# A change to a kernel

A Trainium2 kernel in raw Bass. Each change is traced through the code before it is run; then its result is given, and at the end why.

## The inputs

From the reference program:

~~~python
D_MODEL = 2048
BATCH = 1
SEQ = 512
DEPTH = 1
HEAD_DIM = 128
N_Q_HEADS = 8
N_KV_HEADS = 2
GQA_GROUP = N_Q_HEADS // N_KV_HEADS
ATTN_WIDTH = N_Q_HEADS * HEAD_DIM
KV_WIDTH = N_KV_HEADS * HEAD_DIM
WINDOW = 128
BLOCK = 128
N_BUCKETS = 32
MAX_DISTANCE = 128
HY_WIDTH = D_MODEL - ATTN_WIDTH
HY_ORDER = 2
SHORT_CONV = 3
POS_BANDS = 16
POS_EMB = 1 + 2 * POS_BANDS
FILTER_HIDDEN = 64
FAST_DECAY_PCT = 0.3
SLOW_DECAY_PCT = 1.5
DECAY_TARGET = 1e-2
MIX_WIDTH = ATTN_WIDTH + HY_WIDTH
IN_COLS = ATTN_WIDTH + 2 * KV_WIDTH + (HY_ORDER + 1) * HY_WIDTH
NORM_GROUP = 128
N_KEYS = 128
N_EXPERTS = N_KEYS * N_KEYS
PEER_HEADS = 8
PEER_QDIM = 256
PEER_QHALF = PEER_QDIM // 2
PEER_TOPK = 16
PEER_CHUNK = 128
NEG = -1e30
kernel_name = "hymba_swa_hyena_peer_deepnorm"
_drawn_inputs = setup_inputs
def setup_inputs(seed: int = 0) -> dict:
    key = jax.random.key(seed)
    ks = iter(jax.random.split(key, 40))
    beta = (8.0 * DEPTH) ** (-0.25)
    def nrm(shape, scale):
        return jax.random.normal(next(ks), shape, jnp.float32) * scale
    L = DEPTH
    return {
        "x": nrm((BATCH, SEQ, D_MODEL), 1.0),
        "ln0_g": 1.0 + nrm((D_MODEL,), 0.02),
        "ln0_b": nrm((D_MODEL,), 0.02),
        "rel_bias": nrm((N_BUCKETS, N_Q_HEADS), 0.5),
        "w_in": nrm((L, D_MODEL, IN_COLS), D_MODEL ** -0.5),
        "sink": nrm((L, N_Q_HEADS), 0.5),
        "conv_w": nrm((L, SHORT_CONV, (HY_ORDER + 1) * HY_WIDTH), 0.6),
        "conv_b": nrm((L, (HY_ORDER + 1) * HY_WIDTH), 0.02),
        "f_w1": nrm((L, POS_EMB, FILTER_HIDDEN), POS_EMB ** -0.5),
        "f_b1": nrm((L, FILTER_HIDDEN), 0.1),
        "f_freq1": 1.0 + nrm((L, FILTER_HIDDEN), 0.1),
        "f_w2": nrm((L, FILTER_HIDDEN, FILTER_HIDDEN), FILTER_HIDDEN ** -0.5),
        "f_b2": nrm((L, FILTER_HIDDEN), 0.1),
        "f_freq2": 1.0 + nrm((L, FILTER_HIDDEN), 0.1),
        "f_w3": nrm((L, FILTER_HIDDEN, HY_ORDER * 2 * HY_WIDTH), FILTER_HIDDEN ** -0.5),
        "hy_bias": nrm((L, HY_ORDER, HY_WIDTH), 0.1),
        "mix_norm_g": 1.0 + nrm((L, MIX_WIDTH), 0.02),
        "w_out": nrm((L, MIX_WIDTH, D_MODEL), beta * MIX_WIDTH ** -0.5),
        "ln1_g": 1.0 + nrm((L, D_MODEL), 0.02),
        "ln1_b": nrm((L, D_MODEL), 0.02),
        "peer_wq": nrm((L, D_MODEL, PEER_HEADS * PEER_QDIM), D_MODEL ** -0.5),
        "peer_subkeys": nrm((L, 2, N_KEYS, PEER_QHALF), PEER_QHALF ** -0.5),
        "peer_u": nrm((L, N_EXPERTS, D_MODEL), D_MODEL ** -0.5),
        "peer_v": nrm((L, N_EXPERTS, D_MODEL), beta),
        "ln2_g": 1.0 + nrm((L, D_MODEL), 0.02),
        "ln2_b": nrm((L, D_MODEL), 0.02),
    }
def setup_inputs(seed=0):
    import zlib
    import numpy as np
    out = dict(_drawn_inputs(seed))
    spreads = {}
    factors = {'sink': 64.0, 'ln2_g': 8.071, 'ln2_b': 7.757}
    for name, (base, spread) in spreads.items():
        noise = np.random.default_rng([zlib.crc32(name.encode()), seed]).standard_normal(out[name].shape)
        drawn = base * np.exp(spread * noise) if base else spread * noise
        out[name] = __import__('jax').numpy.asarray(drawn.astype(out[name].dtype))
    for name, factor in factors.items():
        out[name] = (out[name] * factor).astype(out[name].dtype)
    return out
~~~

## The kernel

This version passes the check below. Parts that the changes do not touch are left out, as marked.

~~~python
import math
from contextlib import ExitStack
import numpy as np
import concourse.bass as bass
from concourse import mybir
F32 = mybir.dt.float32
F32R = mybir.dt.float32r
U32 = mybir.dt.uint32
ALU = mybir.AluOpType
ACT = mybir.ActivationFunctionType
AX_X = mybir.AxisListType.X
P = 128
D = 2048
T = 512
KC = D // P
TT = T // P
NQ, NKV = 8, 2
HY = 1024
HC = HY // P
IN_BLOCKS = NQ + 2 * NKV + 3 * HC
NFILT = 64
FB = 2 * T // P
PH, TOPK, NKEYS = 8, 16, 128
PAIRS = PH * TOPK
HALF = 1024
WB = 2 * HALF
RAW = 4
GROUPS = 32
GC = 4
GT = 64
# ... lines 31 to 37 left out
class Scope(ExitStack):
    def __init__(self, nc, at, prefix=""):
        super().__init__()
        self.prefix = prefix
        self.nc, self.at, self.base = nc, at, -(-nc.sbuf_base // 64) * 64
    def sb(self, name, shape, dt=F32):
        tile = self.nc.alloc_sbuf_tensor_at(self.prefix + name, shape, dt, offset=self.base + self.at)
        self.at += -(-4 * math.prod(shape[1:]) // 64) * 64
        assert self.base + self.at <= self.nc.sbuf_usable_end, name
# ... lines 47 to 49 left out
    def sem(self, name):
        sem = self.enter_context(self.nc.semaphore(self.prefix + name))
        self.callback(self.nc.sync.sem_clear, sem)
        return sem
def load_first_pieces(sp, raw, raw_landed, weights):
    for i in range(RAW):
        sp.dma_start(raw[:, i, :], weights[i // 2, :, i % 2, :]).then_inc(raw_landed[i], 16)
def split_product(pe, out, pairs, first, last):
    n = 3 * len(pairs)
    i = 0
    for s_hi, s_lo, m_hi, m_lo in pairs:
        for a, b in ((s_hi, m_hi), (s_hi, m_lo), (s_lo, m_hi)):
# ... lines 62 to 69 stand in the diff
        stats = s.sb(f"{name}_stats", [P, TT, 4, 6])
        minus_mean = s.sb(f"{name}_minus_mean", [P, TT])
        mv = s.sb(f"{name}_meanvar", [P, TT, 2])
        std = s.sb(f"{name}_std", [P, TT])
# ... lines 74 to 79 left out
        var_ready = s.sem(f"{name}_var_ready")
        std_ready = s.sem(f"{name}_std_ready")
        centred = s.sem(f"{name}_centred")
        y_ready = s.sem(f"{name}_y_ready")
# ... lines 84 to 90 stand in the diff
            sp.dma_start(gb[:, :], gain.partition_broadcast(P)).then_inc(params_landed, 16)
            sp.dma_start(bb[:, :], bias.partition_broadcast(P)).then_inc(params_landed, 16)
            if ahead is not None:
                load_first_pieces(sp, *ahead)
            if store is not None:
# ... lines 96 to 102 stand in the diff
            def link(ins):
                links[0] += 1
                ins.then_inc(chain, 1)
                dve.wait_ge(chain, links[0])
            dve.memset(eps[:, :], 1e-5).then_inc(eps_set, 1)
            def statistics(t):
                if x_landed is not None:
                    dve.wait_ge(x_landed[t], 16)
                for q in range(4):
                    ins = dve.bn_stats(stats[:, t, q, :], X[:, t, q * 512:(q + 1) * 512])
                link(ins)
                link(dve.bn_aggr(mv[:, t, :], stats[:, t, :, :]))
                dve.tensor_scalar(minus_mean[:, t:t + 1], mv[:, t, 0:1], -1.0, None, ALU.mult).then_inc(var_ready, 1)
            def normalise(t):
# ... lines 117 to 121 left out
                link(dve.scalar_tensor_tensor(X[:, t, :], X[:, t, :], rstd[:, t:t + 1], gb[:, :], ALU.mult, ALU.mult))
                dve.tensor_tensor(X[:, t, :], X[:, t, :], bb[:, :], ALU.add).then_inc(y_ready, 1)
            def low_parts(t):
                for q in range(4):
                    dve.wait_ge(hi_ready, 4 * t + q + 1)
                    hi = split[0][:, 4 * q:4 * q + 4, t * P:(t + 1) * P].bitcast(F32)
                    dve.tensor_tensor(split[1][:, 4 * q:4 * q + 4, t * P:(t + 1) * P],
# ... lines 129 to 131 left out
            for t in range(TT):
# ... lines 133 to 135 left out
                if split is not None and t >= 1:
                    low_parts(t - 1)
            if split is not None:
                low_parts(TT - 1)
        def high_parts(act, t):
            for q in range(4):
                act.wait_ge(bank_turned, 4 * t + q + 1)
                act.activation(split[0][:, 4 * q:4 * q + 4, t * P:(t + 1) * P],
                               turned[:, q, :].rearrange("p (k t) -> p k t", k=4), ACT.Copy).then_inc(hi_ready, 1)
            if alpha_after:
                act.activation(X[:, t, :], X[:, t, :], ACT.Copy, scale=ALPHA)
        @block.scalar
        def _(act):
            act.wait_ge(eps_set, 1)
            for t in range(TT):
                act.wait_ge(var_ready, t + 1)
                act.activation(std[:, t:t + 1], mv[:, t, 1:2], ACT.Sqrt, bias=eps[:, :]).then_inc(std_ready, 1)
                act.activation(X[:, t, :], X[:, t, :], ACT.Identity, bias=minus_mean[:, t:t + 1]).then_inc(centred, 1)
                if split is not None and t >= 1:
                    high_parts(act, t - 1)
            if split is not None:
                high_parts(act, TT - 1)
        if split is not None:
            @block.tensor
            def _(pe):
                for t in range(TT):
                    pe.wait_ge(y_ready, t + 1)
                    for q in range(4):
                        if t >= 1:
                            pe.wait_ge(lo_ready, 4 * (t - 1) + q + 1)
                        for k in range(4):
# ... lines 167 to 173 stand in the diff
        acc = s.ps(f"{name}_acc", [P, 2, 512])
        hi_ready = s.sem(f"{name}_hi_ready")
        lo_ready = s.sem(f"{name}_lo_ready")
        block_done = s.sem(f"{name}_block_done")
        bank_free = s.sem(f"{name}_bank_free")
        n_groups = n_blocks // 4
        block = s.enter_context(nc.Block())
        @block.sync
        def _(sp):
            def load(g, i):
                sp.dma_start(raw[:, i % RAW, :], weights[g * 4 + i // 2, :, i % 2, :]).then_inc(raw_landed[i % RAW], 16)
            with sp.Fori(0, n_groups - 1) as g:
                for i in range(8):
                    sp.wait_ge(lo_ready, g * 8 + (i + 1))
                    load(g, i + RAW)
            for i in range(8 - RAW):
                sp.wait_ge(lo_ready, (n_groups - 1) * 8 + i + 1)
                load(n_groups - 1, i + RAW)
        @block.scalar
        def _(act):
            def high(g, j):
                for i in (2 * j, 2 * j + 1):
                    act.wait_ge(raw_landed[i % RAW], g * 32 + 16 * (i // RAW + 1))
                    act.activation(w_hi[:, j % 2, (i % 2) * HALF:(i % 2 + 1) * HALF], raw[:, i % RAW, :],
# ... lines 198 to 201 left out
                    act.activation(out[:, g * 4 + j, :], acc[:, j % 2, :], ACT.Copy).then_inc(bank_free, 1)
                    if j + 2 < nexts:
                        high(g, j + 2)
# ... lines 205 to 210 stand in the diff
        @block.vector
        def _(dve):
            with dve.Fori(0, n_groups) as g:
                for i in range(8):
                    dve.wait_ge(hi_ready, g * 8 + (i + 1))
                    at = (i // 2) % 2, slice((i % 2) * HALF, (i % 2 + 1) * HALF)
                    dve.tensor_tensor(w_lo[:, at[0], at[1]], raw[:, i % RAW, :], w_hi[:, at[0], at[1]].bitcast(F32),
                                      ALU.subtract).then_inc(lo_ready, 1)
        @block.tensor
        def _(pe):
            with pe.Fori(0, n_groups) as g:
                for j in range(4):
                    pe.wait_ge(lo_ready, g * 8 + (2 * j + 2))
                    pe.wait_ge(bank_free, g * 4 + (j + 1))
                    pairs = [(w_hi[:, j % 2, k * P:(k + 1) * P], w_lo[:, j % 2, k * P:(k + 1) * P],
                              x_hi[:, k, :], x_lo[:, k, :]) for k in range(KC)]
                    split_product(pe, acc[:, j % 2, :], pairs, True, True).then_inc(block_done, 1)
def opening_stage(nc, at, x_landed, a, X0, ident, ones, hidden, bias):
    with Scope(nc, at) as s:
# ... lines 230 to 237 left out
        cols = s.sb("filter_cols", [NFILT, 4])
# ... lines 239 to 253 left out
        block = s.enter_context(nc.Block())
        @block.sync
        def _(sp):
# ... lines 257 to 262 left out
            for i, col in enumerate((a["f_b1"], a["f_freq1"], a["f_b2"], a["f_freq2"])):
                sp.dma_start(cols[:, i:i + 1], col).then_inc(landed, 16)
            sp.dma_start(ident[:, :], a["ident"]).then_inc(constants_landed, 16)
# ... lines 266 to 268 left out
            sp.dma_start(bias_rows, rows[:, :].unsqueeze(1).to_broadcast([NQ, P, 512])).then_inc(rows_out, 16)
            sp.wait_ge(rows_out, 16)
            sp.dma_start(bias[:, :, :], bass.AP(bias_rows.tensor, P - 1, [[511, P], [P * 512, NQ], [1, 384]])
# ... lines 272 to 275 left out
        def _(pe):
            pe.wait_ge(tables, 48)
            pe.matmul(rows_acc[0:NQ, :], rb[:, :], onehot[:, :], start=True, stop=True).then_inc(rows_ps, 1)
            pe.wait_ge(landed, 16 * 7)
            pe.matmul(acc[0:NFILT, 0, :], w1s[:, :], z[:, :], start=True, stop=True).then_inc(summed, 1)
            pe.wait_ge(sines, 1)
            pe.matmul(acc[0:NFILT, 1, :], w2s[:, :], hidden[:, :], start=True, stop=True).then_inc(summed, 1)
        @block.vector
        def _(dve):
            links = [0]
            def link(ins):
                links[0] += 1
                ins.then_inc(chain, 1)
# ... lines 289 to 293 left out
            for i in range(2):
                dve.wait_ge(summed, i + 1)
                link(dve.tensor_scalar(arg[:, :], acc[0:NFILT, i, :], cols[:, 2 * i:2 * i + 1],
                                       cols[:, 2 * i + 1:2 * i + 2], ALU.add, ALU.mult))
                link(dve.tensor_scalar(turns[:, :], arg[:, :], 0.5 / math.pi, ROUND_MAGIC, ALU.mult, ALU.add))
                link(dve.tensor_scalar(turns[:, :], turns[:, :], ROUND_MAGIC, None, ALU.subtract))
                link(dve.scalar_tensor_tensor(arg[:, :], turns[:, :], -TWO_PI_HI, arg[:, :], ALU.mult, ALU.add))
                link(dve.scalar_tensor_tensor(arg[:, :], turns[:, :], -TWO_PI_LO, arg[:, :], ALU.mult, ALU.add))
# ... lines 302 to 304 left out
        def _(act):
            for t in range(TT):
                act.dma_start(X0[:, t, :], a["x"][t * P:(t + 1) * P, :]).then_inc(x_landed[t], 16)
            for i in range(2):
                act.wait_ge(reduced, i + 1)
                act.activation(hidden[:, :], arg[:, :], ACT.Sin).then_inc(sines, 1)
def attention_stage(nc, at, low_at, proj, mixT, ident, bias, sink, v_tok, x1_tok, taps_dram, tap_bias_dram):
    first = NQ + 2 * NKV
    with Scope(nc, at) as s, Scope(nc, low_at) as s2:
# ... lines 314 to 348 left out
        block = s.enter_context(nc.Block())
        SCALE = 1.0 / math.sqrt(P)
        TILES = [(n, kb) for n in range(TT) for kb in range(max(0, n - 1), min(TT, n + 2))]
        KEYS = [(P, 384), (0, 384), (0, 384), (0, 256)]
        PLACE = [(0, 0), (1, 0), (2, 0), (0, 256)]
        def scores(n):
            bank, at = PLACE[n]
# ... lines 356 to 359 left out
        def _(sp):
            sp.dma_start(taps[:, :, :], taps_dram).then_inc(tables, 16)
            sp.dma_start(tap_bias[:, :], tap_bias_dram).then_inc(tables, 16)
            sp.dma_start(sink_sb[:, :], sink.partition_broadcast(P)).then_inc(tables, 16)
# ... lines 364 to 413 left out
        def _(dve):
            links = [0]
            def link(ins):
                links[0] += 1
                ins.then_inc(chain, 1)
                dve.wait_ge(chain, links[0])
            def side_taps(j):
                src, dst = proj[:, first + j, :], target(j)
                dve.wait_ge(centre, j + 1)
                dve.scalar_tensor_tensor(dst[:, 1:T], src[:, 0:T - 1], taps[:, j, 0:1], dst[:, 1:T],
                                         ALU.mult, ALU.add).then_inc(left, 1)
                dve.wait_ge(left, j + 1)
                dve.scalar_tensor_tensor(dst[:, 0:T - 1], src[:, 1:T], taps[:, j, 2:3], dst[:, 0:T - 1],
                                         ALU.mult, ALU.add).then_inc(done, 1)
# ... lines 428 to 435 left out
            for i in range(NQ + 1):
                if i < NQ:
# ... lines 438 to 446 left out
                    dve.tensor_scalar(nm[:, b, :], m[:, b, :], sink_sb[:, i:i + 1], -1.0, ALU.max,
                                      ALU.mult).then_inc(max_ready, 1)
# ... lines 449 to 461 left out
        def _(act):
            act.wait_ge(tables, 48)
            def centre_tap(j):
# ... lines 465 to 468 left out
                act.activation(target(j), proj[:, first + j, :], ACT.Identity, scale=taps[:, j, 1:2],
                               bias=tap_bias[:, j:j + 1]).then_inc(centre, 1)
# ... lines 471 to 477 left out
            for i in range(NQ + 2):
                if i < NQ:
# ... lines 480 to 488 left out
                    act.activation(es[:, b, :], nm[:, b, :], ACT.Exp, bias=sink_sb[:, i:i + 1]).then_inc(exps, 1)
# ... lines 490 to 504 left out
def long_conv_stage(nc, at, o, proj, z_tok, x1_tok, mixT, hidden, idft, dft_dram, idft_dram, decay_dram, w3_dram,
                    hy_bias_dram, ones):
    first = NQ + 2 * NKV
    with Scope(nc, at, f"order{o}_") as s:
# ... lines 509 to 539 left out
        block = s.enter_context(nc.Block())
        def cols(c):
# ... lines 542 to 547 left out
        def _(sp):
            sp.dma_start(w3, w3_dram[:, o * 2048:(o + 1) * 2048]).then_inc(first_landed, 16)
            sp.dma_start(decay, decay_dram).then_inc(first_landed, 16)
            sp.dma_start(bias_row[:, :], hy_bias_dram[o:o + 1, :]).then_inc(first_landed, 16)
            if o == 0:
                sp.dma_start(dft, dft_dram).then_inc(dft_landed, 16)
                sp.dma_start(idft[:, :, :], idft_dram).then_inc(idft_landed, 16)
# ... lines 555 to 620 left out
        def _(dve):
            links = [0]
            def link(ins):
                links[0] += 1
                ins.then_inc(chain, 1)
                dve.wait_ge(chain, links[0])
            dve.wait_ge(first_landed, 16 * 3)
            for i, (t, d, c) in enumerate(JOBS):
                dve.wait_ge(h_ready, i + 1)
                dst = taps_f if d == 0 else taps_b
                dve.tensor_tensor(dst[:, t, cols(c)], acc[:, i % 4, :], decay[:, t, cols(c)],
                                  ALU.mult).then_inc(h_decayed, 1)
# ... lines 633 to 661 left out
            for i in range(8):
                dve.wait_ge(t_ready, i + 1)
                if o == 0:
                    c, t = i // 4, i % 4
                    ins = dve.tensor_tensor(z_tok[:, t, cols(c)], acc[:, i % 4, :], x1_tok[:, t, cols(c)], ALU.mult)
                else:
                    ins = dve.tensor_tensor(mixT[:, 8 + i, :], acc[:, i % 4, :], proj[:, first + i, :], ALU.mult)
                ins.then_inc(t_read, 1)
        @block.gpsimd
        def _(pool):
            for i in range(8):
                c, j = i // 4, i % 4
                pool.wait_ge(k_read, i + 1)
                nc.gpsimd.tensor_tensor(product(j, c), product(j, c), work[:, 0, :], ALU.subtract)
                nc.gpsimd.tensor_tensor(product(4 + j, c), product(4 + j, c), work[:, 1, :],
                                        ALU.add).then_inc(y_ready, 1)
        @block.scalar
        def _(act):
            for i, (t, d, c) in enumerate(JOBS):
                act.wait_ge(h_decayed, i + 1)
                if i >= 2:
                    act.wait_ge(abs_used, i - 1)
                src = taps_f if d == 0 else taps_b
                act.activation(work[:, i % 2, :], src[:, t, cols(c)], ACT.Abs).then_inc(abs_ready, 1)
            for i in range(2 * FB):
                act.wait_ge(u_ready, i + 1)
                act.activation(usp[:, i // 2, cols(i % 2)], acc[:, i % 4, :], ACT.Copy).then_inc(u_kept, 1)
def group_norm_stage(nc, at, mixT, mix_hi, mix_lo, gain_dram, group_rows_dram, group_cols_dram, ahead):
    with Scope(nc, at) as s:
        gain = s.sb("group_gain", [P, KC])
# ... lines 692 to 708 left out
        block = s.enter_context(nc.Block())
        @block.sync
        def _(sp):
            sp.dma_start(gain[:, :], gain_dram).then_inc(landed, 16)
            sp.dma_start(group_rows[:, :, :], group_rows_dram).then_inc(landed, 16)
            sp.dma_start(group_cols[:, :, :], group_cols_dram).then_inc(landed, 16)
            load_first_pieces(sp, *ahead)
        @block.scalar
        def _(act):
            for i in range(KC):
                if i >= 4:
                    act.wait_ge(summed, i - 3)
                act.activation(sq[:, i % 4, :], mixT[:, i, :], ACT.Square).then_inc(squared, 1)
            act.wait_ge(summed, KC)
            act.wait_ge(inverted, 1)
            act.activation(rms[:, :], sums[0:KC, :], ACT.Sqrt, bias=eps[:, :], scale=1.0 / P).then_inc(rooted, 1)
            for i in range(KC):
                act.wait_ge(normed, i + 1)
                act.activation(mix_hi[:, i, :], scaled[:, i, :], ACT.Copy).then_inc(high, 1)
        @block.tensor
        def _(pe):
            pe.wait_ge(landed, 16 * 3)
            for i in range(KC):
                pe.wait_ge(squared, i + 1)
                pe.matmul(sums[0:KC, :], group_rows[:, i, :], sq[:, i % 4, :], start=i == 0,
                          stop=i == KC - 1).then_inc(summed, 1)
            pe.wait_ge(inverted, 2)
            for i in range(KC):
                if i >= 4:
                    pe.wait_ge(normed, i - 3)
                pe.matmul(back[:, i % 4, :], group_cols[:, i, :], rms[:, :], start=True, stop=True).then_inc(spread, 1)
        @block.vector
        def _(dve):
# ... lines 742 to 749 left out
            for i in range(KC + 2):
                if i < KC:
                    dve.wait_ge(spread, i + 1)
                    dve.tensor_tensor(scaled[:, i, :], scaled[:, i, :], back[:, i % 4, :], ALU.mult).then_inc(normed, 1)
# ... lines 754 to 757 left out
def output_stage(nc, at, raw, raw_landed, X, x_dram, weights, mix_hi, mix_lo):
    with Scope(nc, at) as s:
# ... lines 760 to 762 left out
        x_landed = s.sem("wo_x_landed")
# ... lines 764 to 768 left out
        block = s.enter_context(nc.Block())
        @block.sync
        def _(sp):
            def load(g, i):
                sp.dma_start(raw[:, i % RAW, :], weights[g * 4 + i // 2, :, i % 2, :]).then_inc(raw_landed[i % RAW], 16)
            with sp.Fori(0, SLICES - 1) as g:
                for i in range(8):
                    sp.wait_ge(lo_ready, g * 8 + (i + 1))
                    load(g, i + RAW)
            for i in range(8 - RAW):
                sp.wait_ge(lo_ready, (SLICES - 1) * 8 + i + 1)
                load(SLICES - 1, i + RAW)
        @block.scalar
        def _(act):
            def high(g, j):
                for i in (2 * j, 2 * j + 1):
                    act.wait_ge(raw_landed[i % RAW], g * 32 + 16 * (i // RAW + 1))
# ... lines 786 to 792 left out
            act.dma_start(X[:, :, :], x_dram.rearrange("(t p) d -> p t d", p=P)).then_inc(x_landed, 16)
# ... lines 794 to 798 left out
        def add(dve, g):
            dve.wait_ge(x_landed, 16)
# ... lines 801 to 806 left out
        def _(dve):
            def low(g, i):
                dve.wait_ge(hi_ready, g * 8 + (i + 1))
                at = (i // 2) % 2, slice((i % 2) * HALF, (i % 2 + 1) * HALF)
                dve.tensor_tensor(w_lo[:, at[0], at[1]], raw[:, i % RAW, :], w_hi[:, at[0], at[1]].bitcast(F32),
                                  ALU.subtract).then_inc(lo_ready, 1)
            for i in range(4):
                low(0, i)
            for g in range(SLICES):
                for i in range(4, 12 if g + 1 < SLICES else 8):
                    if i == 10:
                        add(dve, g)
                    low(g, i)
                if g + 1 == SLICES:
                    add(dve, g)
        @block.tensor
        def _(pe):
            for g in range(SLICES):
                for j in range(4):
                    pe.wait_ge(lo_ready, g * 8 + 2 * j + 2)
                    for t in range(TT):
                        if j == 0 and g >= 2:
                            pe.wait_ge(bank_free, 4 * (g - 2) + t + 1)
                        rows = slice(t * P, (t + 1) * P)
                        pairs = [(mix_hi[:, 4 * j + k, rows], mix_lo[:, 4 * j + k, rows],
                                  w_hi[:, j % 2, k * 512:(k + 1) * 512], w_lo[:, j % 2, k * 512:(k + 1) * 512])
                                 for k in range(4)]
                        mm = split_product(pe, acc[:, (g % 2) * 4 + t, :], pairs, j == 0, j == 3)
                    mm.then_inc(block_done, 1)
def routing_stage(nc, at, raw, raw_landed, weights, x_hi, x_lo, subkeys, iotas, ident, i1T, i2T, gT):
    with Scope(nc, at) as s:
# ... lines 838 to 842 left out
        S = s.sb("key_scores", [P, 4, TT, NKEYS])
# ... lines 844 to 872 left out
        block = s.enter_context(nc.Block())
        @block.sync
        def _(sp):
            def load(g, i):
                sp.dma_start(raw[:, i % RAW, :], weights[g * 4 + i // 2, :, i % 2, :]).then_inc(raw_landed[i % RAW], 16)
            sp.dma_start(keysT[:, :, :], subkeys.rearrange("s d k -> d s k")).then_inc(landed, 16)
            sp.dma_start(iota16[:, :], iotas[:, 0:TOPK]).then_inc(landed, 16)
            with sp.Fori(0, N - 1) as g:
                for i in range(8):
                    sp.wait_ge(lo_ready, g * 8 + (i + 1))
                    load(g, i + RAW)
            for i in range(8 - RAW):
                sp.wait_ge(lo_ready, (N - 1) * 8 + i + 1)
                load(N - 1, i + RAW)
        @block.tensor
        def _(pe):
# ... lines 889 to 907 left out
            for x in range(3):
                for t in range(TT):
                    mm = pe.transpose(turn_acc[:, x, t * P:(t + 1) * P], picks[:, x, t, :], ident[:, :])
                mm.then_inc(turned, 1)
        @block.scalar
        def _(act):
            def high(g, j):
                for i in (2 * j, 2 * j + 1):
                    act.wait_ge(raw_landed[i % RAW], g * 32 + 16 * (i // RAW + 1))
                    act.activation(w_hi[:, j % 2, (i % 2) * HALF:(i % 2 + 1) * HALF], raw[:, i % RAW, :],
# ... lines 918 to 932 left out
            act.sem_inc(q_ready, 2)
            act.sem_inc(kept, 2)
# ... lines 935 to 943 left out
        def _(pool):
            with pool.Fori(0, N) as g:
                for i in range(8):
                    pool.wait_ge(hi_ready, g * 8 + (i + 1))
                    at = (i // 2) % 2, slice((i % 2) * HALF, (i % 2 + 1) * HALF)
                    nc.gpsimd.tensor_tensor(w_lo[:, at[0], at[1]], raw[:, i % RAW, :],
                                            w_hi[:, at[0], at[1]].bitcast(F32), ALU.subtract).then_inc(lo_ready, 1)
        @block.vector
        def _(dve):
            links = [0]
            def link(ins):
                links[0] += 1
                ins.then_inc(chain, 1)
# ... lines 957 to 977 left out
            def pick(h):
                dve.tensor_copy(best_f[:, :, 2 * h:2 * h + 2, :], best_i[:, :, 2 * h:2 * h + 2, :])
                for t in range(TT):
                    last = dve.tensor_tensor(cand[:, t, :].rearrange("p (a b) -> p a b", a=TOPK),
                                             best[:, t, 2 * h, :].unsqueeze(2).to_broadcast([P, TOPK, TOPK]),
                                             best[:, t, 2 * h + 1, :].unsqueeze(1).to_broadcast([P, TOPK, TOPK]),
# ... lines 984 to 990 left out
                dve.tensor_tensor(top[:, h, :, :], top[:, h, :, :],
                                  total[:, h, :].unsqueeze(2).to_broadcast([P, TT, TOPK]),
                                  ALU.subtract).then_inc(shifted, 1)
                dve.wait_ge(shifted, h + 1)
                for side in range(2):
                    link(dve.tensor_tensor(same[:, :, :, :], part_f[:, side, :, :].unsqueeze(3).to_broadcast([P, TT, TOPK, TOPK]),
                                           iota16[:, :].unsqueeze(1).unsqueeze(1).to_broadcast([P, TT, TOPK, TOPK]),
                                           ALU.is_equal))
                    link(dve.tensor_tensor(same[:, :, :, :], same[:, :, :, :],
                                           best_f[:, :, 2 * h + side, :].unsqueeze(2).to_broadcast([P, TT, TOPK, TOPK]),
                                           ALU.mult))
                    link(dve.tensor_reduce(picks[:, side, :, h * TOPK:(h + 1) * TOPK], same[:, :, :, :], AX_X, ALU.add))
            dve.sem_inc(ranked, 4)
# ... lines 1004 to 1011 left out
            for h in range(PH):
                last = dve.tensor_tensor(picks[:, 2, :, h * TOPK:(h + 1) * TOPK], top[:, h, :, :],
                                         total[:, h, :].unsqueeze(2).to_broadcast([P, TT, TOPK]), ALU.mult)
            last.then_inc(picked, 1)
# ... lines 1016 to 1022 stand in the diff
        cols = s.sb("pick_cols", [P, 3, GT])
        hot = s.sb("onehots", [P, SLOTS, 2, 4, NKEYS])
        G = s.sb("gate_tile", [P, 2, NKEYS, GT])
        acc = s.ps("gate_acc", [P, 4, 4, NKEYS])
        landed = s.sem("iota_landed")
# ... lines 1028 to 1036 stand in the diff
        @block.sync
        def _(sp):
            sp.dma_start(iota[:, :], iotas).then_inc(landed, 16)
            load_first_pieces(sp, *ahead)
            with sp.Fori(0, TILES // 2) as g:
# ... lines 1042 to 1070 stand in the diff
                                       start=True, stop=True)
                    mm.then_inc(used, 1)
# ... lines 1073 to 1084 stand in the diff
                act.sem_inc(stored[b], 16)
            with act.Fori(0, TILES // 2) as g:
                for b in range(2):
                    weight(g, b, 0)
                    act.wait_ge(stored[b], g * 16 + 16)
                    for m in range(BANKS):
                        if m + 1 < BANKS:
                            weight(g, b, m + 1)
# ... lines 1093 to 1099 stand in the diff
        G = s.sb("peer_gates", [P, 2, T // GT, 2 * GT])
        act_f = s.sb("peer_gated", [P, 2, T])
        act_hi = s.sb("peer_gated_hi", [P, GC, T], F32R)
        act_lo = s.sb("peer_gated_lo", [P, GC, T], F32R)
# ... lines 1104 to 1106 left out
        hi_ready = s.sem("peer_hi_ready")
        lo_ready = s.sem("peer_lo_ready")
# ... lines 1109 to 1111 left out
        gated_hi = s.sem("peer_gated_hi_ready")
        gated_lo = s.sem("peer_gated_lo_ready")
        out_ready = s.sem("peer_out_ready")
# ... lines 1115 to 1120 stand in the diff
                q, half = i // 2 % 8, i % 2
                src = u_dram if q < GC else v_dram
                sp.dma_start(raw[:, i % RAW, :], src[(g + i // 16) * GC + q % GC, :, half, :]
                             ).then_inc(raw_landed[i % RAW], 16)
            with sp.Fori(0, LAST) as g:
                for i in range(16):
                    sp.wait_ge(lo_ready, g * 16 + (i + 1))
                    load(g, i + RAW)
            for i in range(16 - RAW):
                sp.wait_ge(lo_ready, LAST * 16 + i + 1)
                load(LAST, i + RAW)
        @block.gpsimd
        def _(pool):
# ... lines 1134 to 1139 stand in the diff
                for k in range(2):
                    pool.wait_ge(gated, g * GC + (2 * k + 2 + 2))
                    load(g + 1, k)
        @block.scalar
        def _(act):
            def high(g, q):
                for i in (2 * q, 2 * q + 1):
                    act.wait_ge(raw_landed[i % RAW], g * 64 + 16 * (i // RAW + 1))
                    act.activation(w_hi[:, q % GC, (i % 2) * HALF:(i % 2 + 1) * HALF], raw[:, i % RAW, :],
                                   ACT.Copy).then_inc(hi_ready, 1)
            def steps(g, more):
# ... lines 1151 to 1153 left out
                    high(g, GC + j)
                if more:
                    for j in range(GC):
# ... lines 1157 to 1162 stand in the diff
            steps(LAST, False)
        @block.vector
        def _(dve):
            def low(g, q):
                for i in (2 * q, 2 * q + 1):
                    dve.wait_ge(hi_ready, g * 16 + (i + 1))
                    part = slice((i % 2) * HALF, (i % 2 + 1) * HALF)
                    dve.tensor_tensor(w_lo[:, q % GC, part], raw[:, i % RAW, :], w_hi[:, q % GC, part].bitcast(F32),
                                      ALU.subtract).then_inc(lo_ready, 1)
            def steps(g, more):
                for j in range(GC):
# ... lines 1174 to 1176 left out
                    dve.tensor_tensor(act_f[:, j % 2, :].rearrange("p (n t) -> p n t", t=GT),
                                      pre[:, j % 2, :].rearrange("p (n t) -> p n t", t=GT),
                                      G[:, j // 2, :, (j % 2) * GT:(j % 2 + 1) * GT], ALU.mult).then_inc(gated, 1)
# ... lines 1180 to 1185 left out
                for j in range(GC):
                    for t in range(TT):
                        dve.wait_ge(out_ready, g * 16 + (4 * j + t + 1))
                        x = X[:, t, j * 512:(j + 1) * 512]
                        dve.tensor_tensor(x, x, acc[:, t, :], ALU.add).then_inc(out_free, 1)
                    if more:
# ... lines 1192 to 1198 stand in the diff
            steps(LAST, False)
        @block.tensor
        def _(pe):
            with pe.Fori(0, GROUPS) as g:
                for j in range(GC):
                    pe.wait_ge(lo_ready, g * 16 + (2 * j + 2))
                    pe.wait_ge(gated, g * GC + (j + 1))
                    pairs = [(w_hi[:, j, k * P:(k + 1) * P], w_lo[:, j, k * P:(k + 1) * P], x_hi[:, k, :],
                              x_lo[:, k, :]) for k in range(KC)]
# ... lines 1208 to 1224 left out
KB = 1024
def build(nc, a):
    W_AT = 137 * KB
    with Scope(nc, 0) as s:
        ident = s.sb("ident", [P, P])
        ones = s.sb("ones", [P, P])
# ... lines 1231 to 1236 stand in the diff
    with Scope(nc, 189 * KB) as s:
        raw = s.sb("raw_weights", [P, RAW, HALF])
        hidden = s.sb("filter_hidden", [NFILT, T])
# ... lines 1240 to 1249 stand in the diff
        x1_tok = s.sb("x1_tok", [P, TT, HY])
    attention_stage(nc, W_AT, 189 * KB, proj, mixT, ident, bias, a["sink"], z_tok, x1_tok, a["conv_w"], a["conv_b"])
    with Scope(nc, W_AT) as s:
        idft = s.sb("idft", [P, FB, T])
    for o in range(2):
        long_conv_stage(nc, W_AT + 16 * KB, o, proj, z_tok, x1_tok, mixT, hidden, idft, a["dft"], a["idft"], a["decay"],
                        a["f_w3"], a["hy_bias"], ones)
    with Scope(nc, 65 * KB) as s:
        mix_hi = s.sb("mix_hi", [P, KC, T], F32R)
        mix_lo = s.sb("mix_lo", [P, KC, T], F32R)
    with Scope(nc, 1 * KB) as s:
        X = s.sb("residual", [P, TT, D])
        h_hi = s.sb("h1T_hi", [P, KC, T], F32R)
        h_lo = s.sb("h1T_lo", [P, KC, T], F32R)
        i1T = s.sb("i1T", [P, T])
        i2T = s.sb("i2T", [P, T])
        gT = s.sb("gT", [P, T])
    with Scope(nc, 0, "w_out_") as s:
        raw_landed = [s.sem(f"landed{i}") for i in range(RAW)]
        group_norm_stage(nc, W_AT, mixT, mix_hi, mix_lo, a["mix_g"], a["group_rows"], a["group_cols"],
                         ahead=(raw, raw_landed, a["w_out"]))
        output_stage(nc, W_AT, raw, raw_landed, X, a["h0_dram"], a["w_out"], mix_hi, mix_lo)
    with Scope(nc, 0, "peer_wq_") as s:
        raw_landed = [s.sem(f"landed{i}") for i in range(RAW)]
        norm_stage(nc, W_AT, "norm1", X, a["ln1_g"], a["ln1_b"], split=(h_hi, h_lo), ident=ident, alpha_after=True,
                   ahead=(raw, raw_landed, a["peer_wq"]))
        routing_stage(nc, 103 * KB, raw, raw_landed, a["peer_wq"], h_hi, h_lo, a["subkeysT"], a["iota"], ident, i1T, i2T,
# ... lines 1277 to 1286 stand in the diff
    large = 8 + (np.log(np.maximum(n, 1).astype(np.float32) / np.float32(8)) / np.float32(math.log(16.0))
                 * np.float32(8)).astype(np.int32)
    return np.where(rel > 0, nb, 0) + np.where(n < 8, n, np.minimum(large, nb - 1))
def constants():
    c = {"ident": np.eye(P), "ones": np.ones((P, P)), "iota": np.tile(np.arange(P), (P, 1))}
# ... lines 1292 to 1319 left out
def layouts(i):
# ... lines 1321 to 1325 left out
    u = i["peer_u"][0].reshape(NKEYS, P, KC, P).transpose(0, 3, 2, 1).reshape(NKEYS, P, 2, HALF)
    a = {
        "x": i["x"][0], "ln0_g": i["ln0_g"], "ln0_b": i["ln0_b"], "rel_bias": i["rel_bias"],
        "w_in": by_columns(i["w_in"][0]), "sink": i["sink"][0],
# ... lines 1330 to 1337 left out
        "subkeysT": i["peer_subkeys"][0].transpose(0, 2, 1), "peer_u": u,
        "peer_v": by_slices(i["peer_v"][0]).reshape(-1, P, 2, HALF),
        "ln2_g": i["ln2_g"][0], "ln2_b": i["ln2_b"][0],
    }
    return {k: np.ascontiguousarray(v) for k, v in a.items()}
def kernel(**inputs):
# ... lines 1344 to 1350 left out
    a["h0_dram"] = nc.dram_tensor("h0_dram", (T, D), F32).ap()
    a["bias_rows"] = nc.dram_tensor("bias_rows", (NQ, P, 512), F32).ap()
    a["g_dram"] = nc.dram_tensor("g_dram", (T // GT, P, NKEYS // 2, 2 * GT), F32).ap()
# ... lines 1354 to 1356 left out
~~~

## The check

Each version is built for the chip and then run in the instruction-level simulator with its race detector on. The run must end, and the outputs must be finite and agree with the reference within bounds. A version can fail by a data race, a semaphore race, a deadlock, NaN or inf, wrong values, a read of memory that it has not written, or a refusal by the build. The simulator fills memory that was never written with NaN and refuses most reads of bytes that still belong to an earlier tile. The race detector takes semaphore waits and drains, with what follows from them, as order. Queue order serves between TensorE's matmuls and transposes, except in the row-tile case below; on another engine it does not order a compute instruction's write after an earlier compute instruction's read, whatever the distance. It also counts as data races, when nothing orders them, two engines on one PSUM bank and 32-partition quadrant, reads included; two matmuls from different row tiles of one tiling mode into one bank and quadrant; and two Pool instructions in which different Q7 cores both read or both write the same 16 partitions, the cores being counted from each operand's start partition. A wait on an engine's compute instruction covers its earlier compute instructions. Most reads of SBUF or PSUM bytes last written under another tensor's name are refused, padding included.

## Change 1, to the kernel above

~~~diff
--- before.py
+++ after.py
@@ -62,8 +62,8 @@
             mm = pe.matmul(out, a, b, start=first and i == 0, stop=last and i == n - 1)
             i += 1
     return mm
-def norm_stage(nc, at, name, X, gain, bias, x_landed=None, split=None, ident=None, store=None, alpha_after=False,
-               ahead=None):
+def norm_stage(nc, at, name, X, gain, bias, x_landed=None, split=None, ident=None, store=None, stored=None,
+               alpha_after=False, ahead=None):
     with Scope(nc, at) as s:
         gb = s.sb(f"{name}_gain", [P, D])
         bb = s.sb(f"{name}_bias", [P, D])
@@ -84,7 +84,6 @@
         bank_turned = s.sem(f"{name}_bank_turned")
         hi_ready = s.sem(f"{name}_hi_ready")
         lo_ready = s.sem(f"{name}_lo_ready")
-        stored = s.sem(f"{name}_stored")
         block = s.enter_context(nc.Block())
         @block.sync
         def _(sp):
@@ -96,7 +95,6 @@
                 for t in range(TT):
                     sp.wait_ge(y_ready, t + 1)
                     sp.dma_start(store[t * P:(t + 1) * P, :], X[:, t, :]).then_inc(stored, 16)
-                sp.wait_ge(stored, 16 * TT)
         @block.vector
         def _(dve):
             links = [0]
@@ -167,7 +165,7 @@
                             c = 4 * q + k
                             mm = pe.transpose(turned[:, q, k * P:(k + 1) * P], X[:, t, c * P:(c + 1) * P], ident[:, :])
                         mm.then_inc(bank_turned, 1)
-def projection_stage(nc, at, name, raw, raw_landed, weights, n_blocks, x_hi, x_lo, out):
+def projection_stage(nc, at, name, raw, raw_landed, place_free, weights, n_blocks, x_hi, x_lo, out):
     with Scope(nc, at) as s:
         w_hi = s.sb(f"{name}_w_hi", [P, 2, WB], F32R)
         w_lo = s.sb(f"{name}_w_lo", [P, 2, WB], F32R)
@@ -205,6 +203,7 @@
             act.sem_inc(bank_free, 2)
             high(0, 0)
             high(0, 1)
+            act.wait_ge(place_free, 16 * TT)
             with act.Fori(0, n_groups - 1) as g:
                 steps(g, 6)
             steps(n_groups - 1, 4)
@@ -1016,7 +1015,7 @@
             for x, dst in enumerate((i1T, i2T, gT)):
                 dve.wait_ge(turned, x + 1)
                 dve.tensor_copy(dst[:, :], turn_acc[:, x, :])
-def gate_stage(nc, at, i1T, i2T, gT, iotas, g_dram, ahead):
+def gate_stage(nc, at, i1T, i2T, gT, iotas, g_dram, stored, ahead):
     with Scope(nc, at) as s:
         SLOTS = 4
         iota = s.sb("iota128", [P, NKEYS])
@@ -1028,9 +1027,9 @@
         cols_ready = s.sem("pick_cols_ready")
         hot_ready = s.sem("onehots_ready")
         weighted = s.sem("onehots_weighted")
+        fourth_ready = s.sem("fourth_banks_ready")
         used = s.sem("bank_multiplied")
         bank_kept = s.sem("gate_banks_kept")
-        stored = [s.sem(f"gates_stored{i}") for i in range(2)]
         TILES = T // GT
         BANKS = GT // 4
         block = s.enter_context(nc.Block())
@@ -1042,29 +1041,38 @@
                 for b in range(2):
                     sp.wait_ge(bank_kept, g * (2 * BANKS) + ((b + 1) * BANKS + 4))
                     sp.dma_start(g_dram[g * 2 + b], G[:, b, :, :].rearrange("p a b -> p (a b)")).then_inc(stored[b], 16)
-            for b in range(2):
-                sp.wait_ge(stored[b], 16 * TILES // 2 + 16)
         @block.vector
         def _(dve):
             dve.wait_ge(landed, 16)
             with dve.Fori(0, TILES) as g:
-                dve.wait_ge(hot_ready, g * BANKS + 1)
-                dve.wait_ge(weighted, g * BANKS + 1)
+                dve.wait_ge(fourth_ready, g * (BANKS // 4) + 1)
+                dve.wait_ge(weighted, g * (3 * BANKS // 4) + 1)
                 for x, src in enumerate((i1T, i2T, gT)):
                     dve.tensor_copy(cols[:, x, :], src[:, bass.ds(g * GT, GT)]).then_inc(cols_ready, 1)
                 dve.wait_ge(cols_ready, g * 3 + 3)
                 for m in range(BANKS):
                     dve.wait_ge(used, g * BANKS + (m + 1))
-                    dve.tensor_tensor(hot[:, m % SLOTS, :, :, :],
-                                      iota[:, :].unsqueeze(1).unsqueeze(1).to_broadcast([P, 2, 4, NKEYS]),
-                                      cols[:, 0:2, 4 * m:4 * m + 4].unsqueeze(3).to_broadcast([P, 2, 4, NKEYS]),
-                                      ALU.is_equal).then_inc(hot_ready, 1)
+                    sides = 1 if m % 4 == 3 else 2
+                    ins = dve.tensor_tensor(hot[:, m % SLOTS, 0:sides, :, :],
+                                            iota[:, :].unsqueeze(1).unsqueeze(1).to_broadcast([P, sides, 4, NKEYS]),
+                                            cols[:, 0:sides, 4 * m:4 * m + 4].unsqueeze(3).to_broadcast([P, sides, 4, NKEYS]),
+                                            ALU.is_equal)
+                    if sides == 2:
+                        ins.then_inc(hot_ready, 1)
+                    else:
+                        for i in range(4 * m, 4 * m + 4):
+                            ins = dve.tensor_scalar(hot[:, m % SLOTS, 1, i % 4, :], iota[:, :], cols[:, 1, i:i + 1],
+                                                    cols[:, 2, i:i + 1], ALU.is_equal, ALU.mult)
+                        ins.then_inc(fourth_ready, 1)
         @block.tensor
         def _(pe):
             pe.sem_inc(used, SLOTS)
             with pe.Fori(0, TILES) as g:
                 for m in range(BANKS):
-                    pe.wait_ge(weighted, g * BANKS + (m + 2))
+                    if m % 4 == 3:
+                        pe.wait_ge(fourth_ready, g * (BANKS // 4) + (m // 4 + 2))
+                    else:
+                        pe.wait_ge(weighted, g * (3 * BANKS // 4) + (m // 4 * 3 + m % 4 + 2))
                     pe.wait_ge(bank_kept, g * BANKS + (m + 1))
                     for i in range(4):
                         mm = pe.matmul(acc[:, m % 4, i, :], hot[:, m % SLOTS, 1, i, :], hot[:, m % SLOTS, 0, i, :],
@@ -1073,12 +1081,14 @@
         @block.scalar
         def _(act):
             def weight(g, b, m):
-                act.wait_ge(hot_ready, g * (2 * BANKS) + (b * BANKS + m + 1 + 1))
+                if m % 4 == 3:
+                    return
+                act.wait_ge(hot_ready, g * (3 * BANKS // 2) + (b * 3 * BANKS // 4 + m // 4 * 3 + m % 4 + 1))
                 for i in range(4):
                     part = hot[:, m % SLOTS, 1, i, :]
                     ins = act.activation(part, part, ACT.Copy, scale=cols[:, 2, 4 * m + i:4 * m + i + 1])
                 ins.then_inc(weighted, 1)
-            act.sem_inc(hot_ready, 1)
+            act.sem_inc(fourth_ready, 1)
             act.sem_inc(weighted, 1)
             act.sem_inc(bank_kept, 4)
             for b in range(2):
@@ -1093,7 +1103,7 @@
                         act.wait_ge(used, g * (2 * BANKS) + (b * BANKS + m + 1 + SLOTS))
                         act.activation(G[:, b, :, 4 * m:4 * m + 4], acc[:, m % 4, :, :].rearrange("p t k -> p k t"),
                                        ACT.Copy).then_inc(bank_kept, 1)
-def peer_stage(nc, at, raw, raw_landed, X, x_hi, x_lo, u_dram, v_dram, g_dram):
+def peer_stage(nc, at, raw, raw_landed, gates_stored, X, x_hi, x_lo, u_dram, v_dram, g_dram):
     with Scope(nc, at) as s:
         w_hi = s.sb("peer_w_hi", [P, GC, WB], F32R)
         w_lo = s.sb("peer_w_lo", [P, GC, WB], F32R)
@@ -1115,6 +1125,7 @@
         out_free = s.sem("peer_out_free")
         block = s.enter_context(nc.Block())
         LAST = GROUPS - 1
+        ALL_STORED = 16 * (T // GT) // 2 + 16
         @block.sync
         def _(sp):
             def load(g, i):
@@ -1134,6 +1145,8 @@
             def load(g, k):
                 pool.dma_start(G[:, k, :, :], g_dram[:, :, g * 2 + k, :].rearrange("n p x -> p n x")
                                ).then_inc(g_landed[k], 16)
+            for b in range(2):
+                pool.wait_ge(gates_stored[b], ALL_STORED)
             for k in range(2):
                 load(0, k)
             with pool.Fori(0, LAST) as g:
@@ -1157,6 +1170,8 @@
                         act.wait_ge(out_ready, g * 16 + (4 * j + 4))
                         high(g + 1, j)
             for j in range(GC):
+                if j == 2:
+                    act.wait_ge(gates_stored[0], ALL_STORED)
                 high(0, j)
             with act.Fori(0, LAST) as g:
                 steps(g, True)
@@ -1192,7 +1207,10 @@
                         low(g + 1, j)
             dve.sem_inc(gated, 2)
             dve.sem_inc(out_free, 4)
+            dve.wait_ge(gates_stored[0], ALL_STORED)
             for j in range(GC):
+                if j == 2:
+                    dve.wait_ge(gates_stored[1], ALL_STORED)
                 low(0, j)
             with dve.Fori(0, LAST) as g:
                 steps(g, True)
@@ -1231,6 +1249,7 @@
         x_hi = s.sb("h0T_hi", [P, KC, T], F32R)
         x_lo = s.sb("h0T_lo", [P, KC, T], F32R)
         proj = s.sb("proj", [P, IN_BLOCKS, T])
+    with Scope(nc, 101 * KB) as s:
         X0 = s.sb("h0", [P, TT, D])
     with Scope(nc, 177 * KB) as s:
         bias = s.sb("bias", [P, NQ, 384])
@@ -1240,10 +1259,11 @@
     with Scope(nc, 0, "w_in_") as s:
         raw_landed = [s.sem(f"landed{i}") for i in range(RAW)]
         x_landed = [s.sem(f"x_landed{t}") for t in range(TT)]
+        h0_stored = s.sem("h0_stored")
         opening_stage(nc, 65 * KB, x_landed, a, X0, ident, ones, hidden, bias)
         norm_stage(nc, 65 * KB, "norm0", X0, a["ln0_g"], a["ln0_b"], x_landed=x_landed, split=(x_hi, x_lo), ident=ident,
-                   store=a["h0_dram"], ahead=(raw, raw_landed, a["w_in"]))
-        projection_stage(nc, W_AT, "proj_in", raw, raw_landed, a["w_in"], IN_BLOCKS, x_hi, x_lo, proj)
+                   store=a["h0_dram"], stored=h0_stored, ahead=(raw, raw_landed, a["w_in"]))
+        projection_stage(nc, W_AT, "proj_in", raw, raw_landed, h0_stored, a["w_in"], IN_BLOCKS, x_hi, x_lo, proj)
     with Scope(nc, 1 * KB) as s:
         mixT = s.sb("mixT", [P, KC, T])
         z_tok = s.sb("z_tok", [P, TT, HY])
@@ -1277,10 +1297,17 @@
                       gT)
     with Scope(nc, 0, "peer_u_") as s:
         raw_landed = [s.sem(f"landed{i}") for i in range(RAW)]
-        gate_stage(nc, 103 * KB, i1T, i2T, gT, a["iota"], a["g_dram"].rearrange("n p c x -> n p (c x)"),
+        gates_stored = [s.sem(f"gates_stored{i}") for i in range(2)]
+        gate_stage(nc, 103 * KB, i1T, i2T, gT, a["iota"], a["g_dram"].rearrange("n p c x -> n p (c x)"), gates_stored,
                    ahead=(raw, raw_landed, a["peer_u"]))
-        peer_stage(nc, 97 * KB, raw, raw_landed, X, h_hi, h_lo, a["peer_u"], a["peer_v"], a["g_dram"])
-    norm_stage(nc, W_AT, "norm2", X, a["ln2_g"], a["ln2_b"], store=a["out"])
+        peer_stage(nc, 97 * KB, raw, raw_landed, gates_stored, X, h_hi, h_lo, a["peer_u"], a["peer_v"], a["g_dram"])
+    with Scope(nc, 0, "out_") as s:
+        out_stored = s.sem("stored")
+        norm_stage(nc, W_AT, "norm2", X, a["ln2_g"], a["ln2_b"], store=a["out"], stored=out_stored)
+        with nc.Block() as block:
+            @block.sync
+            def _(sp):
+                sp.wait_ge(out_stored, 16 * TT)
 def t5_bucket(rel):
     nb = 16
     n = np.abs(rel)
~~~

### Trace

1. The diff, hunk by hunk.
- `norm_stage`: `stored` becomes a parameter, and its own semaphore and `sp.wait_ge(stored, 16 * TT)` go.
- `projection_stage`: new `place_free`, waited on by ACT before the group loop.
- `gate_stage`: `stored` is passed in, the closing SP waits go, and `fourth_ready` is new. Every fourth bank's one-hots (slot 3) are weighted by DVE instead of ACT. The counts of `hot_ready` and `weighted` change.
- `peer_stage`: waits on `gates_stored` on Pool, ACT and DVE, with `ALL_STORED`.
- `build`: `X0` moves to 101 KB. `h0_stored`, `gates_stored` and `out_stored` live in outer scopes, and a last SP block waits for the output stores.

2. Place of `X0`. Offsets relative to the common base: `x_hi` 1 to 33 KB, `x_lo` 33 to 65, and `proj` has 8+4+24 = 36 blocks of 2 KB, so 65 to 137. `X0` was at 137 to 169 and is now at 101 to 133, inside `proj`. Does a norm or opening buffer reach 101? `norm_stage` at 65 KB has gain and bias (16 KB), stats of 384 bytes and small columns, which ends near 82 KB. The opening stage's allocations are mostly left out. The operands its printed lines use are `[.., 512]` rows of 2 KB or less and small columns, against 36 KB of room. No printed line reaches 101 KB.

3. Stores of `X0` in flight when norm0 ends. Four DMAs each add 16 to `h0_stored`, 64 in all. Which projection writes touch 101 to 133 KB? `w_hi` and `w_lo` take 137 to 153 and 153 to 169, clear of it. `raw` is at 189. `out` is written by `act.activation(out[:, g * 4 + j, :], ...)`, inside `steps`. `act.wait_ge(place_free, 16 * TT)` precedes both calls of `steps`, and `high(0, 0)` and `high(0, 1)` before it write only `w_hi`. The Trainium skill's DMA page says that only the full count means all data has moved. 64 is the whole sum of four DMAs, so no partial mix can meet it. This closes on that wait.

4. Life of `h0_stored`. It belongs to the `w_in_` scope, so the norm0 exit does not clear it. ACT has seen 64 before the projection block ends, and SP clears it after. The later read of `h0_dram` in `output_stage` follows the same wait and the block ends. The stores need only `y_ready`, already met when SP issues them, so ACT's wait cannot hang.

5. Counts in the gate loop. BANKS = 16, TILES = 8. Per tile DVE gives `hot_ready` 12 and `fourth_ready` 4; ACT gives `weighted` 12. Primes: `fourth_ready` 1, `weighted` 1, `hot_ready` 0.
- ACT, m = 0: `hot_ready` >= 1; m = 4: 1*3+0+1 = 4, the fourth increment; m = 14: 9+2+1 = 12. With b = 1, m = 0 it is 13. With g = 3, b = 1, m = 14 it is 72+12+12 = 96 = 8*12.
- PE, m = 0: `weighted` >= 2 = prime + 1; m = 14: 9+2+2 = 13. m = 3: `fourth_ready` >= 2; m = 15: 3+2 = 5. Tile 7, m = 14: 84+13 = 97 = 1+96; m = 15: 28+5 = 33 = 1+32.
- DVE at the start of tile g: 4g+1 and 12g+1. At tile 1 these are 5 and 13, exactly everything from tile 0.

All agree.

6. Can `cols` be overwritten while still read? DVE's last reader in a tile is the fourth `tensor_scalar` of m = 15, which increments `fourth_ready`. The wait for 4g+1 covers it and all earlier DVE instructions. ACT's last reader is the weighting of m = 14, covered by 12g+1. PE does not read `cols`. The new reads follow `dve.wait_ge(cols_ready, g * 3 + 3)`.

7. Slot 3. At m = 3, DVE writes side 0 with `sides = 1`, then `hot[:, 3, 1, i % 4, :]` for i = 12 to 15, indices 0 to 3. `then_inc` is on the last one, and a wait on it covers the earlier four. Does the next overwrite, at m = 7, come after PE's read? It waits `used` >= 16g+8. `used` starts at 4 and reaches 8 only after bank 3's matmuls, each bank incrementing on its last. ACT skips m % 4 == 3 and so never touches slot 3. The other slots keep the chain DVE, `hot_ready`, ACT, `weighted`, PE, `used`.

8. Values and legality. `(iota == cols[1, i]) * cols[2, i]` is what equality followed by ACT's scale gave. Both pointer scalars are `[P, 1]` F32 in SBUF, sharing a dtype as the Trainium skill's page on DVE scalar operands asks. Input and output are full 128-partition SBUF tiles. The one-side broadcast is `[P, 1, 4, 128]` on all three operands.

9. Could different increments meet a `fourth_ready` wait? DVE waits for >= 1 before its first increment, and only ACT's prime can meet that. So PE's 2 needs prime plus DVE. `hot_ready` has one incrementer. No race follows.

10. Deadlock in the gate loop? DVE fills m = 0 to 3 on the primed `used` = 4; m = 4 needs bank 0, which needs ACT's `weight(g, b, 0)`, issued before anything blocks. At iteration 3 ACT wants `hot_ready` for m = 4, which needs only bank 0. DVE's next tile needs the weighting of m = 14, issued in ACT's iteration 13. Nothing circular appears.

11. Gate stores in flight into `peer_stage`. Offsets in bytes from 103 KB: iota 512, `cols` 768, `hot` 16384, so gate `G` starts at 120.25 KB. Half 0 is 120.25 to 152.25 and half 1 is 152.25 to 184.25. Peer at 97 KB: `w_hi` 97 to 129 (8 KB each j), `w_lo` 129 to 161, gates 161 to 169, `act_f` 169 to 173, `act_hi` 173 to 181, `act_lo` 181 to 189.
- ACT: `w_hi` j = 0, 1 end at 113. j = 2 is 113 to 121 and touches half 0; the `gates_stored[0]` wait stands before it.
- DVE: `w_lo` j = 0 starts at 129, in half 0, waited for. j = 1 ends at 145. j = 2 is 145 to 153, crossing 152.25, and the `gates_stored[1]` wait stands before it.
- Pool: loads into 161 to 169 and reads of `g_dram` follow both waits.

12. Can anything reach `act_f` or `act_hi` before half 1 is stored? ACT can pass its four `high(0, j)` without `gates_stored[1]`, since pieces up to 7 need only `lo_ready` 4. ACT's first lines in `steps` are left out. `pre` cannot be in SBUF, as the allocations already end at 189 KB where `raw` starts. `act_f` is written by DVE after all its `low(0, j)`, so after the wait. `act_hi` and `act_lo` derive from `act_f`, whichever engine writes them, and so come later still. This closes on data dependence.

13. `ALL_STORED` = 16*8//2 + 16 = 80. Each `stored[b]` gets 16 from ACT and 4 stores of 16, 80 in all, so the wait needs every one. ACT's prime precedes every store, since SP waits `bank_kept` first. The clear comes at the `peer_u_` exit, after the peer block, where these waits were passed.

14. Output. The norm2 stores add 64 to `out_stored`. The norm scope's clears do not include it, the last block waits for 64, and only then is it cleared. Nothing writes `X` in between.

15. Weighing. No count, place or order fails. The riskiest new access is `w_lo` j = 2 over the start of gate half 1, closed by `dve.wait_ge(gates_stored[1], ALL_STORED)`. Next is `proj` over `X0`, closed by ACT's `place_free` wait. What remains is the unprinted opening-stage sizes and ACT's unprinted lines in `steps`. The forecast is a pass.

Verdict before the run: it passes the check (chance of passing: 89 in 100).

### Result

The version passed the check.

## Why change 1 passed

A near version failed with a data race:

~~~text
RaceCondition: Single-core race (core 0)
WRITE(peer_w_lo_6612) without proper synchronization with prior op READ(gate_tile_5935) that updates peer_u_gates_stored0 to 80, but this WRITE only waited on peer_u_gates_stored0 >= 64. The prior op is SDMA packets on HWDGE queue of SP (qSPDynamicHW) engines 0,1,2,3,4,5,6,7,8,9,10,11,12,13,14,15 (#185 on engine 0).
[cut]
~~~

From that version to this one:

~~~diff
--- before.py
+++ after.py
@@ -1126,4 +1126,5 @@
         block = s.enter_context(nc.Block())
         LAST = GROUPS - 1
+        ALL_STORED = 16 * (T // GT) // 2 + 16
         @block.sync
         def _(sp):
@@ -1146,5 +1147,5 @@
                                ).then_inc(g_landed[k], 16)
             for b in range(2):
-                pool.wait_ge(gates_stored[b], 16 * (T // GT) // 2 + 16)
+                pool.wait_ge(gates_stored[b], ALL_STORED)
             for k in range(2):
                 load(0, k)
@@ -1170,4 +1171,6 @@
                         high(g + 1, j)
             for j in range(GC):
+                if j == 2:
+                    act.wait_ge(gates_stored[0], ALL_STORED)
                 high(0, j)
             with act.Fori(0, LAST) as g:
@@ -1205,5 +1208,8 @@
             dve.sem_inc(gated, 2)
             dve.sem_inc(out_free, 4)
+            dve.wait_ge(gates_stored[0], ALL_STORED)
             for j in range(GC):
+                if j == 2:
+                    dve.wait_ge(gates_stored[1], ALL_STORED)
                 low(0, j)
             with dve.Fori(0, LAST) as g:
~~~

The easiest place to break is the entry to `peer_stage`. The gate stores are no longer waited for at the end of `gate_stage`, and the peer buffers overlay `gate_tile`. Half 0 of it covers 120.25 to 152.25 KB and half 1 covers 152.25 to 184.25 KB, while `peer_w_lo` covers 129 to 161 KB.

In the near version DVE had no wait of its own before `low(0, j)`. The message says its write to `peer_w_lo` had only `peer_u_gates_stored0 >= 64`, while the reading store raises the semaphore to 80. The 64 is likely inherited from ACT's last `act.wait_ge(stored[b], g * 16 + 16)` at g = 3. The last store of half 0 (64 to 80) was therefore unordered.

`dve.wait_ge(gates_stored[0], ALL_STORED)` before j = 0 closes that, with 16 * 8 // 2 + 16 = 80. The wait on `gates_stored[1]` at j = 2 covers 145 to 153 KB, which crosses into half 1. ACT's wait at j = 2 guards `w_hi` from 113 KB on. That overlap also lacked a wait of its own in the near version, but the message names only `w_lo` (ACT's case: not run).

The deciding rule comes from the message and agrees with the Trainium skill's DMA page: only the full count shows that a DMA has finished.

On a chip. No chip run of this version is shown, and a pass in the simulator leaves that open.

The trace in hindsight. The forecast was right. Steps 11 and 13 decided it: the byte map puts `w_lo` j = 0 at 129 KB inside half 0, and 80 is the whole sum of ACT's 16 and four stores of 16. The near version's message confirms both the overlap and the 80. Step 2 rested on left-out opening-stage allocations, and step 12 on ACT's left-out lines in `steps`, which it met by data dependence. The pass settles both doubts for the simulator. The recounts in steps 5 and 7 hold: 96, 97 and 33 at the last tile, and `used` >= 16g+8 before slot 3 is refilled.

To carry over. When a DMA's completion wait is moved out of one stage into the next, map in bytes which later buffers overlay its source, and check that each engine writing there is first ordered after the full count of the last DMA, by a wait of its own or by what follows from another engine's, not only after a value that an earlier wait already gave.
